# A change to a kernel

A Trainium2 kernel in raw Bass. Each change is traced through the code before it is run; then its result is given, and at the end why.

## The inputs

From the reference program:

~~~python
D_MODEL = 2048
BATCH = 1
SEQ = 128
DEPTH = 2
DEC_BATCH = 1
DEC_SEQ = 128
PAST_LEN = 128
GRID_W = 64
D_MIX = D_MODEL
HEAD_DIM = 128
N_HEADS = (D_MIX // 2) // HEAD_DIM
N_KV_HEADS = 2
GROUP = N_HEADS // N_KV_HEADS
D_ATTN = N_HEADS * HEAD_DIM
D_KV = N_KV_HEADS * HEAD_DIM
ROPE_THETA = 10000.0
Q_BLOCK = 128
D_CONV = D_MIX // 4
CONV_WIDTH = 3
D_RWKV = D_MIX // 4
RWKV_HEAD = 64
RWKV_HEADS = D_RWKV // RWKV_HEAD
DECAY_RANK = 32
A_RANK = 32
GATE_RANK = 96
D_RWKV_IN = 3 * D_RWKV + DECAY_RANK + A_RANK + GATE_RANK
D_IN = D_ATTN + 2 * D_KV + 3 * D_CONV + D_RWKV_IN
SPLIT_IN = [D_ATTN, D_ATTN + D_KV, D_ATTN + 2 * D_KV, D_ATTN + 2 * D_KV + D_CONV,
            D_ATTN + 2 * D_KV + 2 * D_CONV, D_ATTN + 2 * D_KV + 3 * D_CONV]
SPLIT_RWKV = [D_RWKV, 2 * D_RWKV, 3 * D_RWKV, 3 * D_RWKV + DECAY_RANK,
              3 * D_RWKV + DECAY_RANK + A_RANK]
D_FF = -(-(8 * D_MODEL) // (3 * 256)) * 256
N_MOD = 6
EPS = 1e-6
GN_EPS = 64e-5
def setup_inputs(seed: int = 0) -> dict:
    key = jax.random.key(seed)
    ks = jax.random.split(key, 32)
    def nrm(i, shape, scale):
        return jax.random.normal(ks[i], shape, jnp.float32) * scale
    L, D = DEPTH, D_MODEL
    return {
        'x_prompt': nrm(0, (BATCH, SEQ, D), 1.0),
        'x_sample': nrm(1, (DEC_BATCH, DEC_SEQ, D), 1.0),
        'cache_k': nrm(2, (DEC_BATCH, L, PAST_LEN, N_KV_HEADS, HEAD_DIM), 1.0),
        'cache_v': nrm(3, (DEC_BATCH, L, PAST_LEN, N_KV_HEADS, HEAD_DIM), 1.0),
        'state_rwkv': nrm(4, (DEC_BATCH, L, 2, RWKV_HEADS, RWKV_HEAD, RWKV_HEAD), 0.1),
        'c': nrm(5, (DEC_BATCH, D), 1.0),
        'c_ctx': nrm(6, (D,), 1.0),
        'w_ada': nrm(7, (L, D, N_MOD * D), D ** -0.5),
        'b_ada': nrm(8, (L, N_MOD * D), 0.01),
        'norm_g': 1.0 + nrm(9, (L, 4, D), 0.05),
        'w_in': nrm(10, (L, D, D_IN), D ** -0.5),
        'q_norm': 1.0 + nrm(11, (L, HEAD_DIM), 0.05),
        'k_norm': 1.0 + nrm(12, (L, HEAD_DIM), 0.05),
        'conv_w': nrm(13, (L, CONV_WIDTH, D_CONV), CONV_WIDTH ** -0.5),
        'rwkv_mu': 0.5 + nrm(14, (L, D_RWKV_IN), 0.1),
        'rwkv_w0': nrm(15, (L, 2, D_RWKV), 1.0),
        'rwkv_w_up': nrm(16, (L, 2, DECAY_RANK, D_RWKV), 0.1),
        'rwkv_a0': nrm(17, (L, 2, D_RWKV), 0.1),
        'rwkv_a_up': nrm(18, (L, 2, A_RANK, D_RWKV), 0.1),
        'rwkv_g_up': nrm(19, (L, GATE_RANK, D_RWKV), GATE_RANK ** -0.5),
        'rwkv_k_k': 0.85 + nrm(20, (L, D_RWKV), 0.02),
        'rwkv_k_a': 1.0 + nrm(21, (L, D_RWKV), 0.02),
        'rwkv_r_k': nrm(22, (L, RWKV_HEADS, RWKV_HEAD), 0.1),
        'rwkv_ln_g': 1.0 + nrm(23, (L, D_RWKV), 0.05),
        'rwkv_ln_b': nrm(24, (L, D_RWKV), 0.01),
        'w_out': nrm(25, (L, D_MIX, D), D_MIX ** -0.5),
        'w_gate': nrm(26, (L, D, D_FF), D ** -0.5),
        'w_up': nrm(27, (L, D, D_FF), D ** -0.5),
        'w_down': nrm(28, (L, D_FF, D), D_FF ** -0.5),
    }
def setup_inputs(seed=0):
    import zlib
    import numpy as np
    out = dict(_drawn_inputs(seed))
    spreads = {}
    factors = {'state_rwkv': 8.0, 'q_norm': 8.0, 'rwkv_ln_g': 6.694, 'rwkv_ln_b': 54.455}
    for name, (base, spread) in spreads.items():
        noise = np.random.default_rng([zlib.crc32(name.encode()), seed]).standard_normal(out[name].shape)
        drawn = base * np.exp(spread * noise) if base else spread * noise
        out[name] = __import__('jax').numpy.asarray(drawn.astype(out[name].dtype))
    for name, factor in factors.items():
        out[name] = (out[name] * factor).astype(out[name].dtype)
    return out
~~~

## The kernel

This version passes the check below. Parts that the changes do not touch are left out, as marked.

~~~python
from contextlib import ExitStack
import numpy as np
import concourse.bass as bass
from concourse import mybir
F32 = mybir.dt.float32
F32R = mybir.dt.float32r
U32 = mybir.dt.uint32
ALU = mybir.AluOpType
ACT = mybir.ActivationFunctionType
AX = mybir.AxisListType.X
P = 128
LAYERS = 2
# ... lines 13 to 20 left out
D_RW = 512
RW_HEADS, RH = 8, 64
FT = D_RW // P
OFF_CONV = D_ATT
OFF_RW = OFF_CONV + 3 * D_CONV
RANK, GATE_RANK = 32, 96
# ... lines 27 to 47 left out
ADA_EARLY = 8
FFN_CHUNKS = 3 * CPT
C_ID, C_BO, C_BM, C_LV = 0, 128, 256, 384
C_I2 = C_LV + LEVELS * HALF
C_TRI = C_I2 + HALF
C_COS = C_TRI + 2 * 256
C_SIN = C_COS + P
C_SELT = C_SIN + P
C_ONE = C_SELT + 2
C_HALF = C_ONE + P
C_ALL = C_HALF + 1
COL_MU, COL_W0, COL_A0, COL_KK, COL_KA, COL_RK, COL_LG, COL_LB, COL_CV = 0, 14, 22, 30, 34, 38, 42, 46, 50
ROWS_P = 62
# ... lines 61 to 67 stand in the diff
S_LAYER = S_FFN + FF_TILES * 6
def constants():
    c = np.zeros((P, C_ALL), np.float32)
    i = np.arange(P)
    same = lambda b: (i[:, None] // b == i[None, :] // b).astype(np.float32)
    c[:, C_ID:C_ID + P] = np.eye(P)
    c[:, C_BO:C_BO + P] = same(RH)
    c[:, C_BM:C_BM + P] = same(RH) / RH
    for n in range(LEVELS):
        both = same(1 << n) - same(2 << n)
        c[:, C_LV + n * HALF:C_LV + (n + 1) * HALF] = np.concatenate([both[:HALF, :HALF]] * 2)
    c[:, C_I2:C_I2 + HALF] = np.concatenate([np.eye(HALF)] * 2)
    s, t = i[:, None], i[None, :]
# ... lines 81 to 97 left out
def hybrid_trunk(nc, A, O):
    ctx = ExitStack()
    with ctx:
        def sb(name, shape, dt=F32, at=ctx):
            return at.enter_context(nc.sbuf_tensor(name, shape, dt))
        def sem(name):
            return ctx.enter_context(nc.semaphore(name))
# ... lines 105 to 112 left out
        col = sb("col", [P, COLS])
        muh = sb("muh", [P, 14])
        omu = sb("omu", [P, 14])
        oka = sb("oka", [P, 4])
        wla = sb("wla", [64, 2, D_RW])
        wg = sb("wg", [GATE_RANK, D_RW])
# ... lines 119 to 121 left out
        s0all = sb("s0all", [P, 2, FT, RH])
# ... lines 123 to 128 left out
        bank = [ctx.enter_context(nc.psum_tensor(f"bank{i}", [P, NW], F32)) for i in range(8)]
# ... lines 130 to 147 left out
        with ExitStack() as ph:
            uT = sb("uT", [P, 14, 2, 130], F32, ph)
            with ExitStack() as ph2:
                tmp3 = sb("tmp3", [P, 3, 2, P], F32, ph2)
                rkv = sb("rkv", [P, 3, 2, P], F32, ph2)
                kk = sb("kk", [P, 2, P], F32, ph2)
                ksq = sb("ksq", [P, 2, P], F32, ph2)
# ... lines 155 to 157 left out
                wS = sb("wS", [64, 2, P], F32, ph2)
                gS = sb("gS", [GATE_RANK, P], F32, ph2)
# ... lines 160 to 196 left out
        CT = tmp3[:].rearrange("p n g t -> p (n g t)")[:, 0:8 * HALF].rearrange("p (d s t) -> p d s t", d=2, s=4)
        U = ga[:].rearrange("p d g t -> p (d g t)").rearrange("p (d s t) -> p d s t", d=2, s=4)
        Rs = sa_[:, 2:4].rearrange("p d g t -> p (d g) t")
        SA = be[:].rearrange("p d g t -> p (d g) t")
        bgt = cs[:].rearrange("p d g t -> p (d g t)")[:, 0:4 * P].rearrange("p (d n j) -> p d n j", d=2, n=2)
        passed = sem("passed")
        con_in, c_in, x_in = sem("con_in"), sem("c_in"), sem("x_in")
        cs_done = sem("cs_done")
        raw_full = [sem(f"raw_full{n}") for n in range(SLOTS)]
        hi_ready, lo_ready = sem("hi_ready"), sem("lo_ready")
        chunk_used = sem("chunk_used")
        rows_out, ada_post = sem("rows_out"), sem("ada_post")
        evac_v, evac_s = sem("evac_v"), sem("evac_s")
# ... lines 210 to 216 stand in the diff
        rg_m, rg_T = sem("rg_m"), sem("rg_T")
        rr_v, rp_T = sem("rr_v"), sem("rp_T")
        ac_v, rw_S1, rw_S1s, rw_W2, rw_R2 = (sem(n) for n in ("ac_v", "rw_S1", "rw_S1s", "rw_W2", "rw_R2"))
        cv_T, cv_ch, cv_z, cv_m, cv_out = sem("cv_T"), sem("cv_ch"), sem("cv_z"), sem("cv_m"), sem("cv_out")
        at_ms, at_rs, at_qk, at_T = sem("at_ms"), sem("at_rs"), sem("at_qk"), sem("at_T")
        at_ca, at_cv, at_S, at_mx = sem("at_ca"), sem("at_cv"), sem("at_S"), sem("at_mx")
        at_P, at_Pn, at_PT, at_pa, at_pv = sem("at_P"), sem("at_Pn"), sem("at_PT"), sem("at_pa"), sem("at_pv")
        at_O, at_oa, at_ov, kv_out = sem("at_O"), sem("at_oa"), sem("at_ov"), sem("kv_out")
        u_l, u_z = sem("u_l"), sem("u_z")
        u_T, u_a, u_v, mix_hi = sem("u_T"), sem("u_a"), sem("u_v"), sem("mix_hi")
        lr_mix, lr_act, ab_z = sem("lr_mix"), sem("lr_act"), sem("ab_z")
        rw_v, rw_sq, rw_nrm, rw_ns, rw_rs = sem("rw_v"), sem("rw_sq"), sem("rw_nrm"), sem("rw_ns"), sem("rw_rs")
        rw_stage, rw_lr, rw_sig, rw_aa = sem("rw_stage"), sem("rw_lr"), sem("rw_sig"), sem("rw_aa")
        rw_s0, rw_VS, rw_Vt, rw_c, rw_E = sem("rw_s0"), sem("rw_VS"), sem("rw_Vt"), sem("rw_c"), sem("rw_E")
        rw_kr, rw_A, rw_m, rw_S0s = sem("rw_kr"), sem("rw_A"), sem("rw_m"), sem("rw_S0s")
        rw_bo, rw_bon, rw_bg, rw_bgT, rw_bgs = sem("rw_bo"), sem("rw_bon"), sem("rw_bg"), sem("rw_bgT"), sem("rw_bgs")
        rw_mA = sem("rw_mA")
        rw_bv, rw_lo = sem("rw_bv"), sem("rw_lo")
        rw_R, rw_Rs, rw_SA, rw_SAs = sem("rw_R"), sem("rw_Rs"), sem("rw_SA"), sem("rw_SAs")
        lv_X0, lv_C, lv_U, lv_Us, lv_XM, lv_X = (sem(n) for n in ("lv_X0", "lv_C", "lv_U", "lv_Us", "lv_XM", "lv_X"))
        rw_Y, rw_ST, rw_y, rw_mean, rw_yc, rw_y2 = (sem(n) for n in ("rw_Y", "rw_ST", "rw_y", "rw_mean", "rw_yc", "rw_y2"))
        rw_var, rw_vs, rw_vr, rw_o, rw_hi = (sem(n) for n in ("rw_var", "rw_vs", "rw_vr", "rw_o", "rw_hi"))
        ST_v, st_out, y_out = sem("ST_v"), sem("st_out"), sem("y_out")
        ff_s, ff_g, ff_u, ff_T, ff_hi, ff_lo, dn_out = (sem(n) for n in (
# ... lines 241 to 252 left out
        def settle(eng):
            eng.sem_inc(passed, 1)
        def phase_end(eng, who, l, k):
            settle(eng)
# ... lines 257 to 260 left out
            settle(eng)
        class Steps:
            def __init__(self, eng, s, per):
                self.eng, self.s, self.per, self.n = eng, s, per, 0
            def start(self, it):
                self.base, self.n = it * self.per, 0
            def mark(self, ins):
                ins.then_inc(self.s, 1)
                self.n += 1
            def sync(self):
                self.eng.wait_ge(self.s, self.base + self.n)
            def step(self, ins):
                self.mark(ins)
                self.sync()
            def end(self):
                assert self.n == self.per, (self.n, self.per)
        def kept(eng, v):
            return v if isinstance(v, int) else eng.snap(v)
        def col1(c):
            return col[:, c:c + 1]
        def dyn(ap, start, size):
            return ap[:, bass.ds(start, size)]
        block = ctx.enter_context(nc.Block())
        @block.sync
        def _(sp):
# ... lines 286 to 293 left out
            def load_tile(q, w, n0, width=NW):
                for c in range(CPT):
                    load(q, c, w[:, 2 * c:2 * c + 2, bass.ds(n0, width)], width)
            def load_down(q, w, j):
                for c in range(2 * OUT_TILES):
                    n0 = (c // 2) * NW
                    load(q, c, w[:, bass.ds(j * 4 + 2 * (c % 2), 2), n0:n0 + NW])
# ... lines 301 to 337 left out
        def _(act):
            def hi(q, c0, c1, width=NW):
                for c in range(c0, c1):
                    act.wait_ge(raw_full[c % SLOTS], q * 8 + 16 * (c // SLOTS + 1))
                    act.wait_ge(chunk_used, q * 4 + (c + 1 + SLOTS - LEAD))
                    act.activation(hiW[:, c % LEAD, :, 0:width], rawW[:, c % SLOTS, :, 0:width],
                                   ACT.Copy).then_inc(hi_ready, 1)
            def tile_done(q):
                act.wait_ge(chunk_used, q * 4 + (CPT + SLOTS))
            def evac(q, out, b, width=NW):
                tile_done(q)
                act.activation(out, bank[b][:, 0:width], ACT.Copy).then_inc(evac_s, 1)
# ... lines 350 to 352 left out
            def norm(it, tf, sh):
                act.wait_ge(nt_m, it + 1)
                for b in range(8):
# ... lines 356 to 368 left out
                    act.activation(actH[:, 4 * kq:4 * kq + 4, g * P:(g + 1) * P],
                                   tf[:, b % 2].rearrange("p (k t) -> p k t", k=4), ACT.Copy).then_inc(nt_hi, 1)
            def parameters(l, part):
# ... lines 372 to 382 left out
                if part == 1:
                    for c, name in ((COL_KK, "rwkv_k_k"), (COL_KA, "rwkv_k_a"), (COL_LG, "rwkv_ln_g"), (COL_LB, "rwkv_ln_b")):
# ... lines 385 to 390 left out
                if part == 3:
                    tab(wla[0:32], A["rwkv_w_up"][l].rearrange("d r n -> r d n"))
                    tab(wla[32:64], A["rwkv_a_up"][l].rearrange("d r n -> r d n"))
                    tab(wg[:], A["rwkv_g_up"][l])
# ... lines 395 to 401 left out
            def win(l, i0, i1):
                qw, sw = l * Q_LAYER + Q_WIN, l * (WIN_TILES + OUT_TILES)
                for i in range(i0, i1):
# ... lines 405 to 408 left out
                    act.activation(hiW[:, i % LEAD, :, 0:width], rawW[:, i % SLOTS, :, 0:width],
                                   ACT.Copy).then_inc(hi_ready, 1)
                    if i >= CPT + LEAD - 1 and i % CPT == LEAD - 1:
                        win_out(l, t - 1)
            def win_out(l, t):
                n0, width = t * NW, WIN_LAST if t == WIN_TILES - 1 else NW
                act.wait_ge(chunk_used, (l * Q_LAYER + Q_WIN) * 4 + (t * CPT + CPT + SLOTS))
                act.activation(proj[:, 1, n0:n0 + width], bank[(1, 3)[t % 2]][:, 0:width], ACT.Copy).then_inc(evac_s, 1)
            def heads_in(l, g):
# ... lines 418 to 425 left out
                act.activation(qT[:, 0:4], bank[4][:].rearrange("p (h t) -> p h t", h=4), ACT.Copy).then_inc(at_ca, 1)
                act.wait_ge(at_T, it * 3 + 3)
                act.activation(kT[:, :, 0:nk].rearrange("p v (s t) -> p s v t", t=P),
                               bank[6][:, 0:2 * nk].rearrange("p (s v t) -> p s v t", v=2, t=P), ACT.Copy).then_inc(at_ca, 1)
# ... lines 430 to 438 left out
            def probs(l, g):
                it = l * 2 + g
                act.wait_ge(at_PT, it * 2 + 1)
                for k in range(g + 1):
                    e = act.activation(pT[:, k, 0:4], bank[4 + 2 * k][:].rearrange("p (h t) -> p h t", h=4), ACT.Copy)
                e.then_inc(at_pa, 1)
            def heads_out(l, g):
                act.wait_ge(at_O, (l * 2 + g) * 2 + 1)
                act.activation(mixF[:, 0:4, g * P:(g + 1) * P], bank[6][:].rearrange("p (h t) -> p h t", h=4),
                               ACT.Copy).then_inc(at_oa, 1)
            def conv(l):
                for g in range(2):
                    act.wait_ge(cv_T, l * 6 + (g + 1))
                    act.activation(chT[:, g], bank[4 + g][:].rearrange("p (f t) -> p f t", f=4), ACT.Copy).then_inc(cv_ch, 1)
            def turn_u(l, b):
                act.wait_ge(u_T, l * 7 + (2 * b + 1))
                act.activation(uT[:, 4 * b:4 * b + 4, 0, 1:129], bank[(6, 4)[b % 2]][:].rearrange("p (f t) -> p f t", f=4),
                               ACT.Copy).then_inc(u_a, 1)
            def turn_low(l):
                act.wait_ge(u_T, l * 7 + 7)
                act.activation(uT[0:64, 12, :, 1:129], bank[4][0:64, 0:256].rearrange("p (g t) -> p g t", g=2), ACT.Copy)
                act.activation(uT[0:GATE_RANK, 13, :, 1:129],
                               bank[4][0:GATE_RANK, 256:512].rearrange("p (g t) -> p g t", g=2), ACT.Copy).then_inc(u_l, 1)
            def rwkv(l):
# ... lines 463 to 473 stand in the diff
                        e = act.activation(sig[d], bank[1][:, d * 256:(d + 1) * 256], ACT.Sigmoid,
                                           bias=dyn(col, f + (COL_W0 + 4 * d), 1))
                    e.then_inc(rw_sig, 1)
                    for d in range(2):
                        e = act.activation(aa[d], bank[2][:, d * 256:(d + 1) * 256], ACT.Sigmoid,
                                           bias=dyn(col, f + (COL_A0 + 4 * d), 1))
                    e.then_inc(rw_aa, 1)
                    act.wait_ge(rw_ns, it + 1)
                    act.activation(ksq[:], nrm[:], ACT.Sqrt).then_inc(rw_rs, 1)
                    act.wait_ge(rw_VS, it + 1)
                    act.activation(Vt[:], bank[3][:, 0:256].rearrange("p (g c) -> p g c", g=2), ACT.Copy).then_inc(rw_Vt, 1)
                    act.wait_ge(rw_c, it + 1)
# ... lines 486 to 491 left out
                    part = bass.ds(f * 3, 3)
                    act.activation(actH[:, part], mixF[:, part], ACT.Copy).then_inc(mix_hi, 1)
                    act.wait_ge(rw_R, it + 1)
                    act.activation(Rs, bank[6][:].rearrange("p (n i) -> p n i", n=4), ACT.Copy).then_inc(rw_Rs, 1)
                    def levels(n, q, first=False):
                        for w in range(2):
                            for d in range(2):
                                if w or not first:
                                    act.wait_ge(lv_U, n + (2 * w + d + 3))
                                    act.activation(U[:, d], bank[d][:, 0:4 * HALF].rearrange("p (s t) -> p s t", s=4),
                                                   ACT.Copy).then_inc(lv_Us, 1)
                            if w == 0 and first:
                                act.wait_ge(rw_bgT, it + 1)
                                act.activation(bgt, bank[7][:].rearrange("p (d n j) -> p d n j", d=2, n=2),
                                               ACT.Copy).then_inc(rw_bgs, 1)
                    levels(it * (2 * LEVELS), qa + 2, first=True)
                    for v in range(1, LEVELS // 2):
                        levels(kept(act, it * (2 * LEVELS) + v * 4), kept(act, qa + 2 + v * 2))
                    for half, (done, said) in enumerate(((rw_S1, rw_S1s), (rw_SA, rw_SAs))):
                        act.wait_ge(done, it + 1)
                        for d in range(2):
                            hs = halves[d][half]
                            e = act.activation(SA[hs, 2 * d:2 * d + 2], bank[7][hs, 2 * d * P:(2 * d + 2) * P].rearrange(
                                "p (n i) -> p n i", n=2), ACT.Copy, scale=-1.0)
                        e.then_inc(said, 1)
                    act.wait_ge(rw_ST, it + 1)
                    act.activation(STs[:], bank[1][:, 0:2 * RH].rearrange("p (d j) -> p d j", d=2), ACT.Copy).then_inc(ST_v, 1)
                    act.wait_ge(ST_v, it + 1)
                    for d in range(2):
                        act.dma_start(O["new_rwkv"][0][l][d].rearrange("(f h) i j -> f (h i) j", h=2)[f],
# ... lines 522 to 527 stand in the diff
                    act.activation(yy[3], yy[2], ACT.Sqrt).then_inc(rw_vr, 1)
                    act.wait_ge(rw_o, it + 1)
                    act.activation(actH[:, bass.ds(f + 12, 1), :], yy[0].unsqueeze(1), ACT.Copy).then_inc(rw_hi, 1)
                    act.wait_ge(st_out, it * 32 + 32)
                    settle(act)
            def ffn(l):
                ql = l * Q_LAYER
                def gate(q, j):
                    tile_done(q)
                    for g in range(2):
                        act.activation(sg[:, g], bank[g][:], ACT.Sigmoid).then_inc(ff_s, 1)
                def turned(j):
                    for g in range(2):
                        act.wait_ge(ff_T, l * (2 * FF_TILES) + j * 2 + (g + 1))
                        act.activation(ffH[:, :, g * P:(g + 1) * P],
                                       bank[4 + g][:].rearrange("p (k t) -> p k t", k=4), ACT.Copy).then_inc(ff_hi, 1)
                def high(j, i0, i1):
                    for i in range(i0, i1):
# ... lines 546 to 549 left out
                        act.activation(hiW[:, i % LEAD], rawW[:, at % SLOTS], ACT.Copy).then_inc(hi_ready, 1)
# ... lines 551 to 581 left out
            act.activation(csv, bank[0][:, 0:2 * KT].rearrange("p (g k) -> p g k", g=2), ACT.Copy).then_inc(cs_done, 1)
# ... lines 583 to 642 left out
        def _(pool):
# ... lines 644 to 651 left out
            for l in range(LAYERS):
                pool.wait_ge(sq_in, l * 8 + 2)
                settle(pool)
                pool.tensor_scalar(ms, ss, 1.0 / D, EPS, ALU.mult, ALU.add).then_inc(ms_in, 1)
                stats(0, l)
                pool.wait_ge(rs_in, l * 4 + 1)
                settle(pool)
# ... lines 659 to 664 left out
                settle(pool)
                pool.memset(mT[:], 0.0).then_inc(cv_z, 1)
                pool.wait_ge(at_O, l * 4 + 4)
                settle(pool)
                pool.memset(uT[:, :, :, 0:1], 0.0)
                pool.memset(uT[:, :, :, 129:130], 0.0).then_inc(u_z, 1)
                pool.wait_ge(u_T, l * 7 + 7)
                settle(pool)
                pool.memset(AE[:], 0.0)
                pool.memset(BF[:], 0.0).then_inc(ab_z, 1)
                pool.wait_ge(ab_z, l + 1)
                settle(pool)
                for f in range(FT):
                    it = kept(pool, l * FT + f)
                    for h in range(2):
                        hs = slice(RH * h, RH * h + RH)
                        e = pool.tensor_copy(s0bd[hs, :, hs], s0all[hs, :, bass.ds(f, 1), :].rearrange("p d f j -> p (d f) j"))
                    e.then_inc(rw_s0, 1)
# ... lines 683 to 688 stand in the diff
                    for d in range(2):
                        pool.wait_ge(rw_mA, it * 2 + (d + 1))
                        for k, hs in enumerate(halves[0]):
                            settle(pool)
                            pool.tensor_copy(AC[hs, d], AE[hs, d, :, hs]).then_inc(ac_v, 1)
                            pool.wait_ge(ac_v, it * 4 + (2 * d + k + 1))
                    settle(pool)
                    for d in range(2):
                        pool.tensor_tensor(CT[:, d], AC[:, d],
                                           con[:, C_LV:C_LV + HALF].unsqueeze(1).broadcast_to([P, 4, HALF]),
                                           ALU.mult).then_inc(lv_C, 1)
                    pool.wait_ge(lv_C, it * (2 * LEVELS) + 2)
                    settle(pool)
                    for d in range(2):
                        e = pool.tensor_tensor(X[:, d, :, HALF:P], CT[:, d], unit, ALU.add)
                    e.then_inc(lv_X0, 1)
                    pool.wait_ge(lv_X0, it + 1)
                    settle(pool)
                    for v in range(1, LEVELS):
                        n = kept(pool, it * (2 * LEVELS) + v * 2)
                        for d in range(2):
                            pool.wait_ge(lv_U, n + (d + 1))
                            settle(pool)
                            pool.tensor_tensor(CT[:, d], AC[:, d],
                                               con[:, bass.ds(v * HALF + C_LV, HALF)].unsqueeze(1).broadcast_to([P, 4, HALF]),
                                               ALU.mult).then_inc(lv_C, 1)
                    pool.wait_ge(lv_C, it * (2 * LEVELS) + 2 * LEVELS)
                    settle(pool)
# ... lines 717 to 725 left out
        def _(pe):
# ... lines 727 to 880 left out
            def turn_low(l):
                evacuated(l, 9)
                pe.wait_ge(u_a, l * 3 + 2)
                settle(pe)
                for g in range(2):
                    c = OFF_RW + 12 * P
                    pe.transpose(bank[4][0:64, g * P:(g + 1) * P], proj[:, g, c:c + 64], ident)
                    e = pe.transpose(bank[4][0:GATE_RANK, 256 + g * P:256 + (g + 1) * P], proj[:, g, c + 64:c + 160], ident)
                e.then_inc(u_T, 1)
            def rwkv(l):
                pe.wait_ge(u_v, l * 3 + 3)
                settle(pe)
                for f in range(FT):
                    it = kept(pe, l * FT + f)
                    qa = kept(pe, l * Q_LAYER + Q_ADA2 + f * 8)
                    flat = lambda t: t.rearrange("p g t -> p (g t)")
                    ada_chunks(qa, 0, 8, 7)
                    pe.wait_ge(lr_act, l + 1)
                    pe.wait_ge(rw_stage, it + 1)
                    settle(pe)
                    for d in range(2):
                        mm(bank[1][:, d * 256:(d + 1) * 256], wS[0:32, d], flat(xwa[0:32]))
                        mm(bank[2][:, d * 256:(d + 1) * 256], wS[32:64, d], flat(xwa[32:64]))
                    mm(bank[6][:, 0:256], gS[:], flat(xg[:])).then_inc(rw_lr, 1)
                    pe.wait_ge(rw_sq, it + 1)
                    mm(bank[0][:, 0:256], blk1, flat(ksq[:])).then_inc(rw_nrm, 1)
                    pe.wait_ge(rw_v, it + 1)
                    pe.wait_ge(rw_s0, it + 2)
                    for g in range(2):
                        pe.transpose(bank[3][:, g * P:(g + 1) * P], rkv[:, 2, g], ident)
                    for d in range(2):
                        e = pe.transpose(bank[3][:, 256 + d * P:256 + (d + 1) * P], s0bd[:, d], ident)
                    e.then_inc(rw_VS, 1)
                    pe.wait_ge(rr_v, it * 4 + 1)
                    ada_chunks(qa + 2, 0, 6, 7)
                    pe.wait_ge(rw_sig, it + 1)
                    for d in range(2):
                        pe.wait_ge(rw_kr, it * 2 + (d + 1))
                        if d == 1:
                            pe.wait_ge(rw_Vt, it + 1)
                            pe.wait_ge(rw_S0s, it + 1)
                        for m, left in enumerate((be, ga)):
                            if d == 1 and m == 1:
                                pe.wait_ge(rw_mA, it * 2 + 1)
                                settle(pe)
                            for g in range(2):
                                for h in range(2):
                                    hs = slice(RH * h, RH * h + RH)
                                    e = mm(bank[AB_BANK[d][m][h]][:, g * 256:(g + 1) * 256], left[hs, d, g],
# ... lines 930 to 937 stand in the diff
                                mm(bank[6][:, n * P:(n + 1) * P], KR[:, d, g, 0], S0s[:, d], True, False)
                            for h in range(2):
                                e = mm(bank[6][:, n * P + h * RH:n * P + (h + 1) * RH], BF[:, d, 2 * g + h, 0:P],
                                       Vt[:, g, h * RH:(h + 1) * RH], g == 0, True)
                    e.then_inc(rw_R, 1)
                    pe.wait_ge(rw_bo, it + 1)
                    mm(bank[3][:, 0:256], blk1, flat(nrm[:])).then_inc(rw_bon, 1)
                    pe.wait_ge(rw_bv, it + 1)
                    settle(pe)
                    def levels(n, m, v, first=False):
                        for w in range(2):
                            for d in range(2):
                                pe.wait_ge(lv_C, n + (2 * w + d + 1))
                                pe.wait_ge(lv_X, n + (2 * w + d + 1))
                                settle(pe)
# ... lines 953 to 958 left out
                            for d in range(2):
# ... lines 960 to 962 left out
                                settle(pe)
# ... lines 964 to 985 left out
                    for half, (ready, done) in enumerate(((rw_Rs, rw_S1), (rw_R2, rw_SA))):
                        pe.wait_ge(ready, it + 1)
                        settle(pe)
# ... lines 989 to 996 left out
                        if half == 0:
# ... lines 998 to 1000 left out
                            settle(pe)
# ... lines 1002 to 1020 left out
                    e.then_inc(rw_Y, 1)
# ... lines 1022 to 1119 left out
            for l in range(LAYERS):
# ... lines 1121 to 1125 left out
                settle(pe)
# ... lines 1127 to 1161 left out
                pe.wait_ge(ST_v, (l + 1) * FT)
                for i in range(4):
                    free(l, WIN_TILES + i)
                    if i == 1:
                        pe.wait_ge(rw_vs, (l + 1) * FT)
                    gemm(sl + (S_WOUT + i * 2), (0, 1) if i % 2 == 0 else (2, 3), mixed=(l + 1) * FT + 1)
                phase_end(pe, "pe", l, 1)
                residual(l * 2, 2)
                phase_end(pe, "pe", l, 2)
                norm(l * 2 + 1, xs)
                ffn(l)
                phase_end(pe, "pe", l, 3)
                residual(l * 2 + 1, 5)
                phase_end(pe, "pe", l, 4)
        @block.vector
# ... lines 1177 to 1182 stand in the diff
                    dve.wait_ge(hi_ready, s * 4 + (c + 1))
                    slot = c % SLOTS
                    TT(loW[:, slot, :, 0:width], rawW[:, slot, :, 0:width], hiW[:, c % LEAD, :, 0:width].bitcast(F32),
                       ALU.subtract).then_inc(lo_ready, 1)
            def tile_done(q):
                dve.wait_ge(chunk_used, q * 4 + (CPT + SLOTS))
            def evac(q, out, b, width=NW):
                tile_done(q)
                dve.tensor_copy(out, bank[b][:, 0:width]).then_inc(evac_v, 1)
            mod = modT[:].rearrange("p m k g -> p (m k g)")
            def ada(q, i, a):
                for t in range(2):
# ... lines 1195 to 1197 left out
                for t in range(2):
                    dve.wait_ge(ada_post, a + (t + 1))
                    dve.tensor_copy(mod[:, bass.ds(i * 16 + 8 * t, 8)], bank[4 + t][:, 0:8])
            def scaled(it, xs):
                dve.wait_ge(sq_in, it * 4 + 2)
                TS(ms, ss, 1.0 / D, EPS, ALU.mult, ALU.add).then_inc(ms_in, 1)
                dve.wait_ge(rs_in, it * 2 + 1)
                for g in range(2):
                    TS(xs[:, g], x[:, g], rstd[:, g:g + 1], None, ALU.mult).then_inc(xs_in, 1)
            def norm(it, tf, sh, ng):
                bias = lambda p: col[:, COL_B + p * KT:COL_B + (p + 1) * KT].unsqueeze(2).broadcast_to([P, KT, 2])
                S.step(TT(modT[:, sh], modT[:, sh], bias(sh), ALU.add))
                S.step(TT(modT[:, sh + 1], modT[:, sh + 1], bias(sh + 1), ALU.add))
                S.step(TS(modT[:, sh + 1], modT[:, sh + 1], 1.0, None, ALU.add))
                TT(modT[:, sh + 1], modT[:, sh + 1],
                   col[:, COL_NG + ng * KT:COL_NG + (ng + 1) * KT].unsqueeze(2).broadcast_to([P, KT, 2]), ALU.mult).then_inc(nt_m, 1)
# ... lines 1214 to 1220 left out
                for b in range(0, 8, 2):
# ... lines 1222 to 1225 left out
                    for j in range(4):
                        k = 4 * kq + j
                        e = TS(tf[:, 0, j * P:(j + 1) * P], bank[4 + b % 4][:, j * P:(j + 1) * P],
                               modT[:, sh + 1, k, 0:1], modT[:, sh, k, 0:1], ALU.mult, ALU.add)
# ... lines 1230 to 1232 left out
            def residual(it, part, ng):
                cols = lambda c: col[:, c:c + KT].unsqueeze(2).broadcast_to([P, KT, 2])
                S.step(TT(modT[:, part], modT[:, part], cols(COL_B + part * KT), ALU.add))
                TT(modT[:, part], modT[:, part], cols(COL_NG + ng * KT), ALU.mult).then_inc(rg_m, 1)
                dve.wait_ge(sq_in, it * 4 + 4)
                TS(ms, ss, 1.0 / D, EPS, ALU.mult, ALU.add).then_inc(ms_in, 1)
                dve.wait_ge(rs_in, it * 2 + 2)
                for g in range(2):
                    for n in range(4):
                        c = slice(n * NW, (n + 1) * NW)
                        dve.wait_ge(rg_T, it * 8 + (4 * g + n + 1))
                        S.mark(STT(xs[:, g, c], o[:, g, c], rstd[:, g:g + 1], bank[4 * g + n][:], ALU.mult, ALU.mult))
                    S.sync()
                    S.mark(TT(x[:, g], x[:, g], xs[:, g], ALU.add))
# ... lines 1247 to 1262 left out
            def head_squares(l):
                dve.wait_ge(evac_v, l * (WIN_TILES + OUT_TILES) + 5)
                dve.wait_ge(evac_s, l * (WIN_TILES + OUT_TILES) + 5)
                for g in range(2):
                    S.mark(TT((qc, qs)[g], raw_heads(g), raw_heads(g), ALU.mult))
                win(l, 28, 29)
                S.sync()
                for g in range(2):
                    S.mark(dve.tensor_reduce(qst[:, 64 + 10 * g:74 + 10 * g], (qc, qs)[g], AX, ALU.add))
                S.sync()
                TS(qst[:, 84:104], qst[:, 64:84], 1.0 / HD, EPS, ALU.mult, ALU.add).then_inc(at_ms, 1)
                win(l, 29, 31)
            def head_rows(l, g):
# ... lines 1276 to 1280 left out
                S.step(TT(qk[:], raw_heads(g), per_head(qst[:, 104 + 10 * g:114 + 10 * g], 10, HD), ALU.mult))
            def head_gains(l, g):
                S.mark(TT(qk[:, 0:NH], qk[:, 0:NH], qkw[:, 0:1].broadcast_to([P, NH, HD]), ALU.mult))
                return TT(qk[:, NH:], qk[:, NH:], qkw[:, 1:2].broadcast_to([P, NKV, HD]), ALU.mult)
            def rope_parts(l):
                table = lambda c: con[:, c:c + HD].unsqueeze(1).broadcast_to([P, 10, HD])
                S.mark(TT(qc, qk[:], table(C_COS), ALU.mult))
                for b in range(2):
                    part = lambda t, b: t.rearrange("p h (a b c) -> p h a b c", a=2, b=2)[:, :, :, b]
                    sin = con[:, C_SIN:C_SIN + HD].rearrange("p (a b c) -> p a b c", a=2, b=2)[:, :, b]
                    S.mark(TT(part(qs, b), part(qk[:], 1 - b), sin.unsqueeze(1).broadcast_to([P, 10, 2, 32]), ALU.mult))
            def rope_sum(l):
                S.sync()
                TT(qk[:], qc, qs, ALU.add).then_inc(at_qk, 1)
# ... lines 1295 to 1297 left out
            def maxima(l, g):
                nk = P if g == 0 else 2 * P
                per = NW // nk
                for b in range(NH // per):
                    dve.wait_ge(at_S, l * 6 + 2 * g + (b + 1))
                    S.mark(dve.tensor_reduce(qst[:, 30 + per * b:30 + per * (b + 1)],
                                             bank[4 + b][:].rearrange("p (h s) -> p h s", h=per), AX, ALU.max))
                S.sync()
                TS(qst[:, 40:48], qst[:, 30:38], -SCALE, None, ALU.mult).then_inc(at_mx, 1)
            def sums(l, g):
                nk = P if g == 0 else 2 * P
                dve.wait_ge(at_P, l * 2 + (g + 1))
                S.step(dve.reciprocal(qst[:, 56:64], qst[:, 48:56]))
# ... lines 1311 to 1320 left out
            def conv(l):
# ... lines 1322 to 1328 left out
                for f in range(4):
                    S.mark(TS(cv[:, f], mT[:, f, :, 0:128], col1(COL_CV + f), None, ALU.mult))
                win(l, 54, 55)
                for w in (1, 2):
                    S.sync()
                    for f in range(4):
                        S.mark(STT(cv[:, f], mT[:, f, :, w:w + 128], col1(COL_CV + 4 * w + f), cv[:, f], ALU.mult, ALU.add))
                    win(l, 54 + w, 55 + w)
                S.sync()
                for g in range(2):
                    dve.wait_ge(cv_T, l * 6 + (5 + g))
                    TT(mixF[:, 8:12, g * P:(g + 1) * P], cv[:, :, g], bank[4 + g][:].rearrange("p (f t) -> p f t", f=4),
                       ALU.mult).then_inc(cv_out, 1)
            def turn_u(l, b):
# ... lines 1343 to 1348 stand in the diff
                dve.wait_ge(u_a, l * 3 + 3)
                lr = ((12, 64, xwa), (13, GATE_RANK, xg))
                for n, (k, w, out) in enumerate(lr):
                    S.mark(TT(tmp3[0:w, n], uT[0:w, k, :, 0:128], uT[0:w, k, :, 2:130], ALU.add))
                S.sync()
                for n, (k, w, out) in enumerate(lr):
                    S.mark(TS(tmp3[0:w, n], tmp3[0:w, n], muh[0:w, k:k + 1], None, ALU.mult))
                S.sync()
                for n, (k, w, out) in enumerate(lr):
                    e = STT(out[:], uT[0:w, k, :, 1:129], omu[0:w, k:k + 1], tmp3[0:w, n], ALU.mult, ALU.add)
                e.then_inc(lr_mix, 1)
                dve.wait_ge(lr_mix, l + 1)
                settle(dve)
                flat = lambda t: t.rearrange("p g t -> p (g t)")
                for f in range(FT):
# ... lines 1364 to 1384 stand in the diff
                    dve.wait_ge(rw_sig, it + 1)
                    for d in range(2):
                        for g in range(2):
                            R.mark(dve.tensor_tensor_scan(cs[:, d, g, 1:129], ones, sig[d][:, g * P:(g + 1) * P], 0.0,
                                                          ALU.mult, ALU.add))
                    dve.wait_ge(rw_nrm, it + 1)
                    TS(flat(nrm[:]), bank[0][:, 0:256], KK_EPS, None, ALU.add).then_inc(rw_ns, 1)
                    R.sync()
                    mid = cs[:, :, :, 64:65].rearrange("p d g o -> p d (g o)")
                    TS(amid[:, 0:4].rearrange("p (d g) -> p d g", d=2), mid, ALPHA, None, ALU.mult)
                    TS(amid[:, 4:8].rearrange("p (d g) -> p d g", d=2), mid, -ALPHA, None, ALU.mult).then_inc(rw_c, 1)
                    dve.wait_ge(rw_aa, it + 1)
                    for d in range(2):
                        R.mark(TS(flat(kd[:, d]), aa[d], dyn(col, f + COL_KA, 1), dyn(oka, f, 1), ALU.mult, ALU.add))
                    R.mark(dve.tensor_copy(flat(gT[:]), bank[6][:, 0:256]))
                    R.sync()
                    for d in range(2):
                        R.mark(TT(kd[:, d], kd[:, d], k_, ALU.mult))
                    dve.wait_ge(rw_rs, it + 1)
                    R.step(dve.reciprocal(ksq[:], ksq[:]))
                    R.step(TT(kk[:], kk[:], ksq[:], ALU.mult))
                    for d in range(2):
                        R.mark(TT(flat(be[:, d]), flat(kk[:]), aa[d], ALU.mult))
                    R.sync()
                    dve.wait_ge(rw_E, it + 1)
                    for d in range(2):
                        Ei, Ex, Ev = ((E1[:, d, :, 1:129], E1[:, d, :, 0:128], E2[:, d, :, 1:129]) if d == 0 else
                                      (E2[:, d, :, 0:128], E2[:, d, :, 1:129], E1[:, d, :, 0:128]))
                        TT(KR[:, d, :, 0], kk[:], Ex, ALU.mult)
# ... lines 1414 to 1417 left out
                    for d, mid in ((0, E2[:, 0, 1, 0:1]), (1, E1[:, 1, 1, 128:129])):
                        e = TS(S0s[:, d], bank[3][:, 256 + d * P:256 + (d + 1) * P], mid, None, ALU.mult)
                    e.then_inc(rw_S0s, 1)
                    for d in range(2):
# ... lines 1422 to 1425 left out
                        settle(dve)
                        for m, (dst, done) in enumerate(((AE, rw_mA), (BF, rw_m))):
# ... lines 1428 to 1431 left out
                    part = bass.ds(f * 3, 3)
                    dve.wait_ge(mix_hi, it + 1)
                    TT(actL[:, part], mixF[:, part], actH[:, part].bitcast(F32), ALU.subtract)
                    R.mark(TT(nrm[:], kd[:, 0], kd[:, 1], ALU.add))
                    R.step(TS(ksq[:], r_, dyn(col, f + COL_RK, 1), None, ALU.mult))
                    TT(nrm[:], nrm[:], ksq[:], ALU.mult).then_inc(rw_bo, 1)
                    for d, end in ((0, E1[:, 0, 0, 128:129]), (1, E2[:, 1, 0, 0:1])):
                        TS(bg0[:, d, 0], be[:, d, 0], end, None, ALU.mult)
                        e = TS(bg0[:, d, 1], ga[:, d, 0], end, None, ALU.mult)
# ... lines 1441 to 1445 left out
                    def levels(n, m, v, first=False):
                        for w in range(2):
                            for d in range(2):
                                if w == 0 and first:
                                    dve.wait_ge(lv_U, n + (d + 3))
                                    TT(X[:, d, :, 0:HALF], X[:, d, :, 0:HALF],
                                       bank[d][:, 0:4 * HALF].rearrange("p (s t) -> p s t", s=4), ALU.add).then_inc(lv_X, 1)
                                else:
                                    dve.wait_ge(lv_XM, m + (2 * w + d - 1))
                                    TT(X[:, d], X[:, d], bank[2 + d][:].rearrange("p (s t) -> p s t", s=4),
                                       ALU.add).then_inc(lv_X, 1)
                            if w == 0 and v < 2:
                                dve.wait_ge(rp_T, it * 4 + v + 1)
                                dve.tensor_copy(mod[:, bass.ds(f * 32 + v * 8 + 64, 8)], bank[5][:, 0:8])
                    for v in range(LEVELS // 2):
# ... lines 1461 to 1466 stand in the diff
                        e = TT(Rs[two, 2 * d:2 * d + 2], Rs[two, 2 * d:2 * d + 2],
                               bank[6][two, 2 * d * P:(2 * d + 2) * P].rearrange("p (n i) -> p n i", n=2), ALU.add)
# ... lines 1469 to 1474 stand in the diff
                    dve.wait_ge(rw_y, it + 1)
                    dve.wait_ge(rw_mean, it + 1)
                    TT(y0, y0, bank[2][:, 0:256], ALU.subtract).then_inc(rw_yc, 1)
                    tile_done(qa + 6)
                    dve.tensor_copy(rows3[:, 1], bank[3][:]).then_inc(rr_v, 1)
                    if f == FT - 1:
                        lo(l * S_LAYER + S_WOUT, 0, 2)
                    dve.wait_ge(rw_yc, it + 1)
                    dve.wait_ge(rw_var, it + 1)
                    TS(y2, bank[2][:, 256:512], GN_EPS, None, ALU.add).then_inc(rw_vs, 1)
                    dve.wait_ge(rw_vr, it + 1)
                    R.step(dve.reciprocal(y3, y3))
                    R.step(TT(y0, y0, y3, ALU.mult))
                    R.step(TS(y0, y0, dyn(col, f + COL_LG, 1), dyn(col, f + COL_LB, 1), ALU.mult, ALU.add))
                    R.step(TT(y0, y0, flat(nrm[:]), ALU.add))
                    TT(y0, y0, flat(gT[:]), ALU.mult).then_inc(rw_o, 1)
                    dve.wait_ge(rw_hi, it + 1)
                    TT(actL[:, bass.ds(f + 12, 1)], y0.unsqueeze(1), actH[:, bass.ds(f + 12, 1)].bitcast(F32),
                       ALU.subtract).then_inc(rw_lo, 1)
                    dve.wait_ge(rp_T, it * 4 + 4)
                    dve.tensor_copy(mod[:, bass.ds(f * 32 + 88, 8)], bank[5][:, 0:8])
                    R.end()
            def ffn(l):
# ... lines 1498 to 1516 left out
                def add_down(n):
                    for g in range(2):
                        out = o[:, g, n * NW:(n + 1) * NW]
                        e = TT(out, out, bank[(0 if n % 2 == 0 else 4) + g][:], ALU.add)
# ... lines 1521 to 1595 left out
            for l in range(LAYERS):
# ... lines 1597 to 1603 left out
                S.step(dve.tensor_copy(col[:], bank[1][:, 0:COLS]))
                S.mark(TS(muh[:], col[:, COL_MU:COL_MU + 14], 0.5, None, ALU.mult))
                S.mark(TS(omu[:], col[:, COL_MU:COL_MU + 14], -1.0, 1.0, ALU.mult, ALU.add))
                S.step(TS(oka[:], col[:, COL_KA:COL_KA + 4], -1.0, 1.0, ALU.mult, ALU.add))
# ... lines 1608 to 1622 left out
                S.step(head_gains(l, 1))
# ... lines 1624 to 1671 left out
                S.end()
# ... lines 1673 to 1691 left out
~~~

## The check

Each version is built for the chip and then run in the instruction-level simulator with its race detector on. The run must end, and the outputs must be finite and agree with the reference within bounds. A version can fail by a data race, a semaphore race, a deadlock, NaN or inf, wrong values, a read of memory that it has not written, or a refusal by the build. The simulator fills memory that was never written with NaN and refuses most reads of bytes that still belong to an earlier tile.

## Change 1, to the kernel above

~~~diff
--- before.py
+++ after.py
@@ -61,7 +61,7 @@
 COL_NG = ROWS_P
 COL_B = COL_NG + 4 * KT
 COLS = COL_B + 6 * KT
-VSTEPS, FSTEPS = 68, 27
+VSTEPS, FSTEPS, MSTEPS = 68, 20, 7
 BARS = 5
 S_WOUT = WIN_TILES * 2
 S_FFN = S_WOUT + OUT_TILES * 2
@@ -210,7 +210,7 @@
         par_rows, par_tabs = sem("par_rows"), sem("par_tabs")
         prm_zero, cols_T = sem("prm_zero"), sem("cols_T")
         end_pe, end_act, end_dve, end_pool = sem("end_pe"), sem("end_act"), sem("end_dve"), sem("end_pool")
-        vsteps, fsteps = sem("vsteps"), sem("fsteps")
+        vsteps, fsteps, msteps = sem("vsteps"), sem("fsteps"), sem("msteps")
         sq_in, ms_in, rs_in, xs_in = sem("sq_in"), sem("ms_in"), sem("rs_in"), sem("xs_in")
         nt_T, nt_f, nt_hi, nt_lo = sem("nt_T"), sem("nt_f"), sem("nt_hi"), sem("nt_lo")
         nt_m, nt_fa = sem("nt_m"), sem("nt_fa")
@@ -463,11 +463,14 @@
                 act.wait_ge(lr_mix, l + 1)
                 act.activation(xwa[0:32], xwa[0:32], ACT.Tanh)
                 act.activation(xg[:], xg[:], ACT.Sigmoid).then_inc(lr_act, 1)
+                def stage(f):
+                    act.activation(wS[:], wla[:, :, f * P:(f + 1) * P], ACT.Copy)
+                    act.activation(gS[:], wg[:, f * P:(f + 1) * P], ACT.Copy).then_inc(rw_stage, 1)
                 for f in range(FT):
                     it = kept(act, l * FT + f)
                     qa = kept(act, l * Q_LAYER + Q_ADA2 + f * 8)
-                    act.activation(wS[:], wla[:, :, bass.ds(f * P, P)], ACT.Copy)
-                    act.activation(gS[:], wg[:, bass.ds(f * P, P)], ACT.Copy).then_inc(rw_stage, 1)
+                    if f == 0:
+                        stage(0)
                     act.wait_ge(rw_lo, it + 1)
                     act.wait_ge(rw_lr, it + 1)
                     for d in range(2):
@@ -522,6 +525,8 @@
                                       STs[:, d]).then_inc(st_out, 16)
                     if f == FT - 1:
                         hi(l * Q_LAYER + Q_WOUT, 0, 2)
+                    else:
+                        stage(f + 1)
                     act.wait_ge(rw_yc, it + 1)
                     act.activation(yy[1], yy[0], ACT.Square).then_inc(rw_y2, 1)
                     act.wait_ge(rw_vs, it + 1)
@@ -683,6 +688,8 @@
                     pool.wait_ge(rw_s0, it + 2)
                     unit = con[:, C_I2:C_I2 + HALF].unsqueeze(1).broadcast_to([P, 4, HALF])
                     pool.wait_ge(rw_v, it + 1)
+                    if f:
+                        pool.wait_ge(rw_Y, it)
                     settle(pool)
                     for d in range(2):
                         pool.tensor_copy(X[:, d, :, 0:HALF], unit)
@@ -930,8 +937,9 @@
                                            KR[hs, d, g].rearrange("p a t -> p (a t)"))
                         e.then_inc(rw_A, 1)
                     ada_chunks(qa + 2, 6, 8, 7)
-                    pe.wait_ge(rw_m, it * 2 + 2)
-                    for d in range(2):
+                    for d in range(2):
+                        pe.wait_ge(rw_m, it * 2 + d + 1)
+                        settle(pe)
                         for g in range(2):
                             n = 2 * d + g
                             if g == 1:
@@ -1177,6 +1185,7 @@
         def _(dve):
             S = Steps(dve, vsteps, VSTEPS)
             R = Steps(dve, fsteps, FSTEPS)
+            M = Steps(dve, msteps, MSTEPS)
             TT, TS, STT = dve.tensor_tensor, dve.tensor_scalar, dve.scalar_tensor_tensor
             def lo(s, c0, c1, width=NW):
                 for c in range(c0, c1):
@@ -1343,6 +1352,24 @@
                 dve.wait_ge(u_T, l * 7 + (2 * b + 2))
                 dve.tensor_copy(uT[:, 4 * b:4 * b + 4, 1, 1:129],
                                 bank[(6, 4)[b % 2] + 1][:].rearrange("p (f t) -> p f t", f=4)).then_inc(u_v, 1)
+            def mix_sums(l, f):
+                M.start(l * FT + f)
+                for n in range(3):
+                    a = uT[:, f + 4 * n:f + 4 * n + 1]
+                    M.mark(TT(tmp3[:, n:n + 1], a[:, :, :, 0:128], a[:, :, :, 2:130], ALU.add))
+                M.sync()
+                for n in range(3):
+                    M.mark(TS(tmp3[:, n], tmp3[:, n], muh[:, f + 4 * n:f + 4 * n + 1], None, ALU.mult))
+            def mix_out(l, f):
+                M.sync()
+                for n in range(3):
+                    a = uT[:, f + 4 * n:f + 4 * n + 1, :, 1:129].rearrange("p f g t -> p (f g) t")
+                    e = STT(rkv[:, n], a, omu[:, f + 4 * n:f + 4 * n + 1], tmp3[:, n], ALU.mult, ALU.add)
+                e.then_inc(rw_v, 1)
+                dve.wait_ge(rw_v, l * FT + f + 1)
+                M.step(TS(kk[:], rkv[:, 1], col[:, f + COL_KK:f + COL_KK + 1], None, ALU.mult))
+                TT(ksq[:], kk[:], kk[:], ALU.mult).then_inc(rw_sq, 1)
+                M.end()
             def rwkv(l):
                 dve.wait_ge(u_l, l + 1)
                 dve.wait_ge(u_z, l + 1)
@@ -1364,21 +1391,10 @@
                     it = kept(dve, l * FT + f)
                     qa = kept(dve, l * Q_LAYER + Q_ADA2 + f * 8)
                     R.start(it)
-                    for n in range(3):
-                        a = uT[:, bass.ds(f + 4 * n, 1)]
-                        R.mark(TT(tmp3[:, n:n + 1], a[:, :, :, 0:128], a[:, :, :, 2:130], ALU.add))
-                    R.sync()
-                    for n in range(3):
-                        R.mark(TS(tmp3[:, n], tmp3[:, n], dyn(muh, f + 4 * n, 1), None, ALU.mult))
-                    R.sync()
-                    for n in range(3):
-                        a = uT[:, bass.ds(f + 4 * n, 1), :, 1:129].rearrange("p f g t -> p (f g) t")
-                        e = STT(rkv[:, n], a, dyn(omu, f + 4 * n, 1), tmp3[:, n], ALU.mult, ALU.add)
-                    e.then_inc(rw_v, 1)
-                    dve.wait_ge(rw_v, it + 1)
+                    if f == 0:
+                        mix_sums(l, 0)
+                        mix_out(l, 0)
                     r_, k_, v_ = (rkv[:, n] for n in range(3))
-                    R.step(TS(kk[:], k_, dyn(col, f + COL_KK, 1), None, ALU.mult))
-                    TT(ksq[:], kk[:], kk[:], ALU.mult).then_inc(rw_sq, 1)
                     tile_done(qa)
                     dve.tensor_copy(rows3[:, 0], bank[7][:]).then_inc(rr_v, 1)
                     R.mark(dve.memset(cs[:, :, :, 0:1], 0.0))
@@ -1461,6 +1477,8 @@
                         levels(it * (2 * LEVELS) + v * 4, it * (2 * LEVELS - 2) + v * 4, v, first=v == 0)
                     tile_done(qa + 4)
                     dve.tensor_copy(rows3[:, 0], bank[4][:]).then_inc(rr_v, 1)
+                    if f + 1 < FT:
+                        mix_sums(l, f + 1)
                     dve.wait_ge(rw_W2, it + 1)
                     for d in range(2):
                         two = halves[d][1]
@@ -1469,6 +1487,8 @@
                     e.then_inc(rw_R2, 1)
                     dve.wait_ge(rp_T, it * 4 + 3)
                     dve.tensor_copy(mod[:, bass.ds(f * 32 + 80, 8)], bank[5][:, 0:8])
+                    if f + 1 < FT:
+                        mix_out(l, f + 1)
                     y0, y1, y2, y3 = yy
                     dve.wait_ge(rw_Y, it + 1)
                     dve.tensor_copy(y0, bank[0][:, 0:256]).then_inc(rw_y, 1)
~~~

### Trace

1. Hunks in order.
 - Constants and semaphores: `FSTEPS` goes from 27 to 20. `MSTEPS = 7` and semaphore `msteps` are new.
 - ACT: `wS`, `gS` and `rw_stage` for f+1 move to the end part of trip f, before `act.wait_ge(rw_yc, it + 1)`.
 - Pool: `if f: pool.wait_ge(rw_Y, it)` before `X` is rewritten.
 - PE: the wait for `rw_m` is split per direction, with a settle, before the bank 6 products.
 - DVE: new `M`, `mix_sums`, `mix_out`, on `tmp3`, `rkv`, `kk`, `ksq`, `rw_v`, `rw_sq`. The old block at the head of trip f goes except for f = 0. The sums for f+1 go after `rows3[:, 0]`, and the output for f+1 goes before `dve.wait_ge(rw_Y, it + 1)`.

2. Step counts. `mix_sums` marks 3 + 3, `mix_out` steps once: 7, equal to `MSTEPS`. The removed block held 3 + 3 + 1 marks of `R`, and 27 - 7 = 20. `M.start` uses l*FT+f: base 0 for the first trip, 14 for f = 2, 49 for the last. At f = 0 of layer 1 it is 28, after four trips of 7. Only DVE increments `msteps`, so the waits are exact.

3. Counts of `rw_v`, `rw_sq`, `rw_stage`. Each gets one increment per trip: at f = 0 inside the trip, then for f+1 inside trip f under `f + 1 < FT` or the `else`. At f = 3 none is added. Layer 1 begins with 4 of each, and its f = 0 gives 5 = it + 1. No count is lost. `stage` slices with a Python f, which is legal.

4. Does `tmp3` still hold live data when `mix_sums(l, f+1)` writes it? `CT` is 512 floats of `tmp3`, and `tmp3` is 768 wide. PE reads `CT` for products signalled by `lv_U`. DVE's last level waits for `lv_XM` at it*10 + 8 + 2, all ten of the trip. Those products need ACT's `lv_Us`, itself behind the last `lv_U`. Matmuls complete in program order, so the visible `CT` reads are over. Pool's next write of `CT` comes after `pool.wait_ge(rw_v, it + 1)`, behind the STT reads of `tmp3`. The level reads close on `lv_XM`; other readers in left-out PE lines cannot be judged.

5. `rkv`, `kk`, `ksq` of f+1. The printed readers of the old values include DVE's `kd`, `KR`, `be`, the `reciprocal` of `ksq`, the product of `kk` and `ksq`, and the `ksq`/`nrm` bonus, then PE's transposes (behind `rw_VS`), PE's `blk1` product on `ksq` (behind `rw_nrm`) and ACT's Sqrt (behind `rw_rs`). All precede the levels. DVE writes `kk` after waiting on the `rw_v` of its inputs, and squares it after `M.step`. The late additions read `nrm` and `gT`, which the new helpers leave alone. `yy` is defined in left-out lines, so its placement cannot be checked.

6. Pool. An early `rw_v` no longer means that trip f is over. The copy into `X[:, d, :, 0:HALF]` of f+1 could then start before PE's `SA` and Y products are over. The new `pool.wait_ge(rw_Y, it)` restores this: at f = 1 of layer 0 it waits for 1, the Y of f = 0. At f = 0, `rw_v` is still signalled inside its own trip.

7. `wS`, `gS` written early. PE reads them before `rw_lr`, and ACT waited for `rw_lr` it+1 long before in trip f. The tiles are safe to overwrite.

8. What else did `rw_stage` order? PE's f+1 trip starts with `pe.wait_ge(rw_stage, it + 1)`, then writes `bank[1]`, `bank[2][:, d * 256:(d + 1) * 256]` for both d, and `bank[6][:, 0:256]`. Formerly ACT staged f+1 only after trip f's waits on `rw_vs`, `rw_vr`'s successor `rw_o`, and `st_out`. Now it stages before even `rw_yc`.
 - Bank 1: ACT read `STs` from it and waited `ST_v` before `stage(f + 1)`. Ordered.
 - Bank 6: DVE's `Rs` addition precedes `rw_R2`, which PE waited for. Ordered.
 - Bank 2: DVE in trip f runs `TS(y2, bank[2][:, 256:512], GN_EPS, ...)` `.then_inc(rw_vs, 1)` after PE's `rw_var`. Is PE's f+1 write to those columns behind `rw_vs`?

9. Numbers for l = 0, f = 0. ACT raises `rw_stage` to 2 before `rw_yc` reaches 1. PE produces the variance in bank 2 and signals `rw_var` = 1. In f = 1 it runs `ada_chunks(qa, 0, 8, 7)` into bank 7, finds `lr_act` at 1 and `rw_stage` at 2 already, and writes bank 2, columns 256 to 511, at d = 1. DVE's read is signalled by `rw_vs`. DVE's fourth `rr_v` comes before its wait for `rw_var`, so a PE wait on that cannot order it. `pe.wait_ge(rw_sq, it + 1)` comes after the bank 2 writes, and `rw_sq` of f+1 now also precedes the read. The `settle(pe)` concerns PE alone. The only printed PE wait on `rw_vs` is in the W_OUT loop, `(l + 1) * FT`, too late for f = 1. PE's trip tail and the body of `ada_chunks` are left out; no hunk touches them, and the old stage order made such a wait unnecessary. On the printed lines the read and the write are unordered. The Trainium skill's PSUM page states that TensorE writing a bank and quadrant that VectorE reads at the same time is a collision, and needs a semaphore.

10. Bank 0 under the same shift. PE writes the norm product there for f+1. DVE copied `y0` out before `rw_y`, and ACT's square behind `rw_yc` feeds the variance product. A variance matmul depending on that square is behind the copy, so bank 0 is covered.

11. The split `rw_m`. At d = 0, PE writes bank 6 after count it*2+1, while DVE may still be masking d = 1 out of the `AB_BANK[1]` banks. `BF[:, 0]`, `KR[:, 0]` and `S0s` are ready, the last by the earlier `rw_S0s` wait. Whether bank 6 is in `AB_BANK[1]` is in left-out lines. It remains a second open point, not a finding.

12. Weighing. Counts, `tmp3` and `X` hold. The loss is the order `rw_stage` used to carry: the variance read of bank 2 in trip f against the low-rank products of trip f+1, met first at f = 1 of layer 0. A hidden `rw_vs` wait in the PE tail would close it. Without one, the expected result is a race report on bank 2 rather than a hang, since every count is still reached.

Verdict before the run: it fails with a data race (chance of passing: 32 in 100).

### Result

The version failed with a data race.

~~~text
PsumBankConflict: PSUM bank conflict (core 0): PE WRITE(bank2) and the earlier DVE READ(bank2) both use PSUM bank 2, partitions 0-31, and nothing orders them: the earlier instruction is DVE instruction #290 and engine PE is only synchronized with DVE instructions through #289.
Prior Instruction I-18327 : DVE TensorScalarPtr wait:S[rw_var]>=1 out=[dt.float32@sigaa_set+512:[[1024, 128], [1, 256]]] in=[dt.float32@bank2_set+256:[[512, 128], [1, 256]], 0.00064] op0=AluOpType.add reverse0=False op1=AluOpType.bypass reverse1=False apply_transpose=False is_tensor_scalar_addr=False is_scalar_tensor_tensor=False is_tensor_tensor_scan=False negate_second_output=False  update:S[rw_vs]++1
Current Instruction I-6908 :  PE Matmult out=[dt.float32@bank2_set:[[512, 128], [1, 256]]] in=[dt.float32@xwa_set+8192:[[256, 32], [1, 256]], dt.float32@wS_set+8192:[[256, 32], [1, 128]]] start_tensor_calc=True stop_tensor_calc=True tile_size=(32, 128) tile_position=(32, 0) 
~~~

## Trying a fix

Steps 8 and 9 found it: DVE #290 is the `y2` read of `bank[2][:, 256:512]`, signalling `rw_vs`, and PE's Matmult is the `wS[32:64, d]` product at f = 1. The moved `stage(f + 1)` dropped that order; PE needs the previous `rw_vs` before its low-rank writes.

~~~diff
--- before.py
+++ after.py
@@ -905,4 +905,6 @@
                     pe.wait_ge(lr_act, l + 1)
                     pe.wait_ge(rw_stage, it + 1)
+                    if f:
+                        pe.wait_ge(rw_vs, it)
                     settle(pe)
                     for d in range(2):
~~~

At f = 1 of layer 0 the wait asks for 1, the `rw_vs` of f = 0, and its `y2` read. DVE's earlier `rows3[:, 1]` copy from bank 3 is then covered too, ahead of PE's transposes. That signal needs only PE work of the finished trip, so no cycle appears, and no count changes. The remaining risk is an access in left-out lines that the early `rw_v` or `rw_stage` also exposed. Chance of passing: 85 in 100.

The patched version passed the check.

The run confirms that the fault is gone and shows no second one; the patched version was not run on a chip. The patch cures the fault. The bank 1 and bank 6 products of trip f+1 now also wait for the variance read, which gives up that overlap. "That signal needs only PE work of the finished trip" is false: `rw_vs` is DVE's, and it also needs ACT's Square, which signals `rw_y2`.

## Why change 1 failed

The rule is on the Trainium skill's PSUM page: TensorE writing a bank and quadrant that VectorE reads at the same time raises `PSUM_COLLISION`, disjoint columns included, and mostly corrupts the read. Before the change, ACT staged f+1 after trip f's `act.wait_ge(rw_vs, it + 1)`, so `rw_stage` carried the order. A run on a chip could end with that error and wrong values (not run).

The trace in hindsight. The forecast was right, with the right cause. Steps 8 and 9 decided it.

Step 9 is inexact in "ACT raises `rw_stage` to 2 before `rw_yc` reaches 1". ACT stages before its own wait on `rw_yc`, but DVE may raise `rw_yc` earlier. The same step names "columns 256 to 511, at d = 1"; the reported write is the earlier d = 0 one, columns 0 to 255, which conflicts by bank and quadrant, with no column in common. Step 8 says that PE's trip "starts with" the wait on `rw_stage`, but `ada_chunks(qa, 0, 8, 7)` and the wait on `lr_act` come before it. Step 5 lists ACT's Sqrt among the readers of `rkv`, `kk` and `ksq`, but `act.activation(ksq[:], nrm[:], ACT.Sqrt)` reads `nrm` and writes `ksq`; the order it names, behind `rw_rs`, still holds.

Steps 4, 5, 9 and 11 leaned on left-out lines. The first result settles that no hidden PE wait covers bank 2. The patched version keeps the split `rw_m` of step 11, the early `rkv` and `tmp3` writes and the Pool wait, so the check accepts them together.

To carry over. When a producer's signal is issued earlier to prefetch data, list every wait the signal used to follow, and check every access that the consumer makes behind it against the accesses that only those waits ordered: in SBUF by the bytes, where either side writes, and in PSUM between two engines by whole bank and quadrant, reads and writes alike.
